# A change to a kernel

A Trainium2 kernel in Tile. Each change is traced through the code before it is run; then its result is given, and at the end why.

## The inputs

From the reference program:

~~~python
D_MODEL = 1024
BATCH = 1
SEQ = 512
DEPTH = 1
PLE_DIM = 256
HEAD_DIM = 64
BRANCH_WIDTH = D_MODEL // 2
N_BRANCHES = 3
NSA_HEADS = BRANCH_WIDTH // HEAD_DIM
NSA_KV_GROUPS = 2
NSA_HPG = NSA_HEADS // NSA_KV_GROUPS
NSA_KV_WIDTH = NSA_KV_GROUPS * HEAD_DIM
NSA_GATE_WIDTH = 3 * NSA_HEADS
CMP_BLOCK = 32
CMP_STRIDE = 16
CMP_HIDDEN = 2 * HEAD_DIM
SEL_BLOCK = 64
SEL_TOPK = 16
WINDOW = 512
Q_BLOCK = 128
SG_GROUPS = 8
SG_CHUNK = 128
RWKV_HEADS = BRANCH_WIDTH // HEAD_DIM
DECAY_LORA = 64
AAA_LORA = 64
RK_SHIFT_WIDTH = 3 * BRANCH_WIDTH + DECAY_LORA + AAA_LORA
IN_SIZES = (BRANCH_WIDTH, 6 * NSA_KV_WIDTH, NSA_GATE_WIDTH, BRANCH_WIDTH,
            BRANCH_WIDTH, BRANCH_WIDTH, BRANCH_WIDTH,
            RK_SHIFT_WIDTH, BRANCH_WIDTH, N_BRANCHES * D_MODEL)
N_IN = 7 * BRANCH_WIDTH + 6 * NSA_KV_WIDTH + NSA_GATE_WIDTH + RK_SHIFT_WIDTH + N_BRANCHES * D_MODEL
NORM_EPS = 1e-6
LN_EPS = 1e-5
GN_EPS = 64e-5
MASK_NEG = -1e30
FORCE_BONUS = 1e4
~~~

The reference program's inputs, by name, type and shape:

~~~text
x: float32 [1, 512, 1024]
p: float32 [1, 1, 512, 256]
norm_g: float32 [1, 1024]
w_in: float32 [1, 1024, 9112]
cmp_w1: float32 [1, 2, 32, 64, 128]
cmp_w2: float32 [1, 2, 128, 64]
cmp_pe: float32 [1, 2, 32, 64]
sg_ln_g: float32 [1, 512]
sg_ln_b: float32 [1, 512]
sg_w: float32 [1, 8, 128, 128]
sg_b: float32 [1, 8, 128]
rk_mu: float32 [1, 1664]
rk_w0: float32 [1, 512]
rk_w2: float32 [1, 64, 512]
rk_a0: float32 [1, 512]
rk_a2: float32 [1, 64, 512]
rk_kk: float32 [1, 8, 64]
rk_ka: float32 [1, 8, 64]
rk_rk: float32 [1, 8, 64]
rk_lnx_g: float32 [1, 512]
rk_lnx_b: float32 [1, 512]
w_branch: float32 [1, 3, 512, 1024]
w_o: float32 [1, 1024, 1024]
ple_norm_g: float32 [1, 1024]
w_ple_gate: float32 [1, 1024, 1024]
w_ple_proj: float32 [1, 256, 1024]
final_norm_g: float32 [1024]
~~~

## The kernel

This version passes the check below.

~~~python
import math
from contextlib import ExitStack
import concourse.bass as bass
import concourse.tile as tile
from concourse import mybir
from concourse.masks import make_identity
from concourse._compat import with_exitstack
F32 = mybir.dt.float32
R = mybir.dt.float32r
BF = mybir.dt.bfloat16
AF = mybir.ActivationFunctionType
OP = mybir.AluOpType
AX = mybir.AxisListType
PSUM = bass.MemoryType.PSUM
NEG = -1e30
WE, NR, NH, NL = 1024,2,3,3
C0 = math.exp(-0.5)
O_NQ, O_NKC, O_NVC, O_NKS, O_NVS, O_NKW, O_NVW = 0, 512, 640, 768, 896, 1024, 1152
O_NZ, O_SU, O_SV, O_SZ, O_RS, O_RZ, O_MG = 1304, 1816, 2328, 2840, 3352, 5016, 5528
def f(ap):
    return ap.bitcast(F32)
@with_exitstack
def hybrid_kernel(ctx, tc, x, p, norm_g, w_in, cmp_w1, cmp_w2, cmp_pe, sg_ln_g, sg_ln_b, sg_w, sg_b,
                  rk_mu, rk_w0, rk_w2, rk_a0, rk_a2, rk_kk, rk_ka, rk_rk, rk_lnx_g, rk_lnx_b,
                  w_branch, w_o, ple_norm_g, w_ple_gate, w_ple_proj, final_norm_g, out, dbg=None):
    nc = tc.nc
    V, S, G, PE, SY = nc.vector, nc.scalar, nc.gpsimd, nc.tensor, nc.sync
    x, p, w_in = x[0], p[0, 0], w_in[0]
    w_branch, w_o, w_pg, w_pp = w_branch[0], w_o[0], w_ple_gate[0], w_ple_proj[0]
    out = out[0]
    def dump(name, ap):
        if dbg is not None and name in dbg:
            SY.dma_start(dbg[name], ap)
    const = ctx.enter_context(tc.tile_pool(name="const", bufs=1))
    wp = ctx.enter_context(tc.tile_pool(name="wp", bufs=2))
    kp_ctx = ExitStack()
    keep = kp_ctx.enter_context(tc.tile_pool(name="keep", bufs=1))
    pmm = ctx.enter_context(tc.tile_pool(name="pmm", bufs=2, space=PSUM))
    def mm(o, a, b, start, stop, **kw):
        PE.matmul(o, a, b, start=start, stop=stop, **kw)
    ph_ = {"l": V}
    def wload(segs, nk):
        n = sum(s[2] for s in segs)
        m = nk * n
        raw = wp.tile([128, WE], F32, tag="wr", name="wr", bufs=NR)
        h = wp.tile([128, WE], R, tag="wh", name="wh", bufs=NH)
        l = wp.tile([128, WE], R, tag="wl", name="wl", bufs=NL)
        v = raw[:, :m].rearrange("p (k n) -> p k n", n=n)
        o = 0
        for w, c0, cn, k0 in segs:
            SY.dma_start(v[:, :, o:o + cn], w.rearrange("(k p) c -> p k c", p=128)[:, k0:k0 + nk, c0:c0 + cn])
            o += cn
        S.copy(h[:, :m], raw[:, :m])
        ph_["l"].tensor_tensor(l[:, :m], raw[:, :m], f(h[:, :m]), OP.subtract)
        return (h[:, :m].rearrange("p (k n) -> p k n", n=n), l[:, :m].rearrange("p (k n) -> p k n", n=n))
    def wparts(segs, nk):
        per = WE // sum(s[2] for s in segs)
        hs, ls = [], []
        for k0 in range(0, nk, per):
            kn = min(per, nk - k0)
            h, l = wload([(w, c0, cn, k0) for w, c0, cn in segs], kn)
            for k in range(kn):
                hs.append(h[:, k, :])
                ls.append(l[:, k, :])
        return hs, ls
    ident = const.tile([128, 128], F32, name="ident")
    make_identity(nc, ident)
    identb = const.tile([128, 128], BF, name="identb")
    V.tensor_copy(identb, ident)
    trib = const.tile([128, 128], BF, name="trib")
    G.memset(trib, 0.0)
    G.affine_select(out=trib, in_=trib, pattern=[[-1, 128]], compare_op=OP.is_ge, fill=NEG, base=0,
                    channel_multiplier=1)
    cmask = const.tile([128, 4, 32], F32, name="cmask")
    G.memset(cmask, 0.0)
    G.affine_select(out=cmask, in_=cmask, pattern=[[128, 4], [-16, 32]], compare_op=OP.is_ge, fill=NEG,
                    base=-31, channel_multiplier=1)
    rowm = const.tile([128, 1], F32, name="rowm")
    G.memset(rowm, 1.0)
    G.affine_select(out=rowm, in_=rowm, pattern=[[0, 1]], compare_op=OP.is_ge, fill=0.0, base=-31,
                    channel_multiplier=1)
    gmask = const.tile([128, 2, 64], F32, name="gmask")
    G.memset(gmask, 1.0)
    for r in (0, 64):
        for ar in range(2):
            G.affine_select(out=gmask[r:r + 64, ar, :], in_=gmask[r:r + 64, ar, :], pattern=[[1, 64]],
                            compare_op=OP.is_ge, fill=0.0, base=ar - 1, channel_multiplier=-1)
    smask = const.tile([128, 8, 64], F32, name="smask")
    G.memset(smask, 1.0)
    G.memset(smask[:, :, 0:1], 0.0)
    tri = const.tile([128, 128], F32, name="tri")
    G.memset(tri, 1.0)
    G.affine_select(out=tri, in_=tri, pattern=[[1, 128]], compare_op=OP.is_ge, fill=0.0, base=0,
                    channel_multiplier=-1)
    mhalf = const.tile([128, 32], F32, name="mhalf")
    G.memset(mhalf, -0.5)
    bones = const.tile([128, 128], F32, name="bones")
    G.memset(bones, 0.0)
    G.memset(bones[0:64, 0:64], 1.0)
    G.memset(bones[64:128, 64:128], 1.0)
    hind = const.tile([128, 4, 8], F32, name="hind")
    G.memset(hind, 0.0)
    for q in range(4):
        for e in range(2):
            G.memset(hind[e * 64:e * 64 + 64, q, 2 * q + e:2 * q + e + 1], 1.0)
    prow = const.tile([128, 128], F32, name="prow")
    G.memset(prow, 0.0)
    pcol = {}
    row = 0
    pls = []
    for nm, src in (("norm_g", norm_g), ("mu", rk_mu), ("w0", rk_w0), ("a0", rk_a0),
                    ("kk", rk_kk.rearrange("o h j -> o (h j)")), ("ka", rk_ka.rearrange("o h j -> o (h j)")),
                    ("rk", rk_rk.rearrange("o h j -> o (h j)")), ("lnx_g", rk_lnx_g), ("lnx_b", rk_lnx_b),
                    ("ple_g", ple_norm_g), ("sg_b", sg_b.rearrange("o g t -> o (g t)"))):
        n = src.shape[1] // 128
        pls.append((prow[row:row + n, :], src[0].rearrange("(a b) -> a b", b=128)))
        pcol[nm] = row
        row += n
    pcol["pe"] = row
    for kv in range(2):
        for lh in range(2):
            pls.append((prow[row + kv * 16:row + kv * 16 + 16, lh * 64:lh * 64 + 64],
                        cmp_pe[0, kv, lh * 16:lh * 16 + 16, :]))
    row += 32
    assert row <= 128
    def load_params():
        for o, i in pls:
            S.dma_start(o, i)
    par = const.tile([128, 128], F32, name="par")
    def pc(nm, i=0, n=1):
        return par[:, pcol[nm] + i:pcol[nm] + i + n]
    hp_ctx = ExitStack()
    hp = hp_ctx.enter_context(tc.tile_pool(name="hp", bufs=1, side="right"))
    hH = hp.tile([128, 8, 512], R, name="hH")
    hL = hp.tile([128, 8, 512], R, name="hL")
    def fm_block(c0, n, evac, w=None, srcH=None, srcL=None, nk=8, pool=None):
        hs, ls = wparts([(w_in if w is None else w, c0, n)], nk)
        sH, sL = (hH, hL) if srcH is None else (srcH, srcL)
        ps = pmm.tile([128, 512], F32, tag="mm", name="mm_ps")
        for k in range(nk):
            mm(ps[:n], hs[k], sH[:, k, :], k == 0, False)
            mm(ps[:n], hs[k], sL[:, k, :], False, False)
            mm(ps[:n], ls[k], sH[:, k, :], False, k == nk - 1)
        evac(ps)
    def tm_chunk(segs, srcH, srcL, nk, evac):
        n = sum(s[2] for s in segs)
        hs, ls = wparts(segs, nk)
        for t in range(4):
            ts = slice(t * 128, (t + 1) * 128)
            ps = pmm.tile([128, 512], F32, tag="mm", name="mm_ps")
            for k in range(nk):
                mm(ps[:, :n], srcH[:, k, ts], hs[k], k == 0, False)
                mm(ps[:, :n], srcH[:, k, ts], ls[k], False, False)
                mm(ps[:, :n], srcL[:, k, ts], hs[k], False, k == nk - 1)
            evac(t, ps)
    xp_ctx = ExitStack()
    xp = xp_ctx.enter_context(tc.tile_pool(name="xp", bufs=1))
    xps = xp_ctx.enter_context(tc.tile_pool(name="xps", bufs=2, space=PSUM))
    pt = xp.tile([128, 4, 256], F32, name="pt")
    SY.dma_start(pt, p.rearrange("(t q) d -> q t d", q=128))
    xs_ = xp.tile([128, 4, 1024], F32, name="xs_")
    ssx = xp.tile([128, 4], F32, name="ssx")
    rsx = xp.tile([128, 4], F32, name="rsx")
    for t in range(4):
        S.dma_start(xs_[:, t, :], x[t * 128:(t + 1) * 128, :])
    load_params()
    dr = {}
    for nm, w in (("su", 512), ("sv", 512), ("sz", 512), ("pp", 1024)):
        dr[nm] = tc.dram_tile([512, w], F32, name="dr_" + nm)
    pH = xp.tile([128, 2, 512], R, name="pH")
    pL = xp.tile([128, 2, 512], R, name="pL")
    for k in range(2):
        ps = xps.tile([128, 512], F32, tag="xt", name="pt_ps")
        for t in range(4):
            PE.transpose(ps[:, t * 128:(t + 1) * 128], pt[:, t, k * 128:(k + 1) * 128], ident)
        S.copy(pH[:, k, :], ps)
        V.tensor_tensor(pL[:, k, :], ps, f(pH[:, k, :]), OP.subtract)
    for cc in range(2):
        def ev_p(t, ps, cc=cc):
            st = xp.tile([128, 512], F32, tag="pst", name="pst", bufs=3)
            S.copy(st, ps)
            SY.dma_start(dr["pp"][t * 128:(t + 1) * 128, cc * 512:cc * 512 + 512], st)
        tm_chunk([(w_pp, cc * 512, 512)], pH, pL, 2, ev_p)
    pp_ps = xps.tile([128, 128], F32, tag="xt", name="par_ps")
    PE.transpose(pp_ps, prow, ident)
    V.tensor_copy(par, pp_ps)
    for t in range(4):
        ts = slice(t * 128, (t + 1) * 128)
        sqj = xp.tile([128, 1024], F32, tag="sqj", name="sqj", bufs=2)
        S.activation(sqj, xs_[:, t, :], AF.Square, accum_out=ssx[:, t:t + 1])
        V.tensor_scalar(rsx[:, t:t + 1], ssx[:, t:t + 1], 1.0 / 1024, 1e-6, op0=OP.mult, op1=OP.add)
        G.tensor_tensor(rsx[:, t:t + 1], rsx[:, t:t + 1], mhalf[:, 0:1], OP.pow)
        V.tensor_scalar(xs_[:, t, :], xs_[:, t, :], rsx[:, t:t + 1], None, op0=OP.mult)
        for a in range(2):
            ks = slice(4 * a, 4 * a + 4)
            ps = xps.tile([128, 4, 128], F32, tag="xt", name="xt_ps")
            for k in range(4):
                PE.transpose(ps[:, k, :], xs_[:, t, (4 * a + k) * 128:(4 * a + k + 1) * 128], ident)
            tg = xp.tile([128, 4, 128], F32, tag="tg", name="tg", bufs=2)
            V.tensor_tensor(tg, ps, pc("norm_g", 4 * a, 4).unsqueeze(2).to_broadcast([128, 4, 128]), OP.mult)
            S.copy(hH[:, ks, ts], tg)
            V.tensor_tensor(hL[:, ks, ts], tg, f(hH[:, ks, ts]), OP.subtract)
    xp_ctx.close()
    hw = const.tile([128, 3, 4], F32, name="hw")
    V.tensor_scalar(hw[:, 0, :], pc("w0", 0, 4), 0.5, None, op0=OP.mult)
    V.tensor_scalar(hw[:, 1, :], pc("a0", 0, 4), 0.5, None, op0=OP.mult)
    V.tensor_scalar(hw[:, 2, :], pc("ka", 0, 4), 0.5, None, op0=OP.mult)
    kam = const.tile([128, 4], F32, name="kam")
    V.tensor_scalar(kam, hw[:, 2, :], -1.0, 1.0, op0=OP.mult, op1=OP.add)
    nsaY = keep.tile([128, 4, 512], F32, name="nsaY")
    AR = keep.tile([128, 2, 4, 512], F32, name="AR")
    kt_, rt = AR[:, 0], AR[:, 1]
    vt = keep.tile([128, 4, 512], F32, name="vt")
    wla = keep.tile([128, 512], F32, name="wla")
    nsa_ctx = ExitStack()
    nsa = nsa_ctx.enter_context(tc.tile_pool(name="nsa", bufs=1))
    qst = nsa.tile([128, 4, 2, 512], R, name="qst")
    kst = [nsa.tile([128, 2, 2, 512], R, name=f"kst{b}") for b in range(2)]
    vst = nsa.tile([128, 4, 2, 2, 128], R, name="vst")
    kcst = nsa.tile([128, 2, 64], R, name="kcst")
    vcst = nsa.tile([32, 2, 128], R, name="vcst")
    gate = nsa.tile([128, 4, 24], F32, name="gate")
    cp_ctx = ExitStack()
    cpp = cp_ctx.enter_context(tc.tile_pool(name="cpp", bufs=1))
    cps = cp_ctx.enter_context(tc.tile_pool(name="cps", bufs=1, space=PSUM))
    kc2 = cpp.tile([128, 2, 2, 512], F32, name="kc2")
    def ev_v(t, ps):
        pv = ps[:, 0:256].rearrange("p (b g d) -> p b g d", b=2, g=2)
        S.copy(vst[:, t, :, :, 0:64], pv)
        V.tensor_tensor(vst[:, t, :, :, 64:128], pv, f(vst[:, t, :, :, 0:64]), OP.subtract)
        S.activation(gate[:, t, :], ps[:, 256:280], AF.Tanh, scale=0.5)
        V.tensor_scalar(gate[:, t, :], gate[:, t, :], 0.5, 0.5, op0=OP.mult, op1=OP.add)
    tm_chunk([(w_in, O_NVS, 128), (w_in, O_NVW, 152)], hH, hL, 8, ev_v)
    ph_["l"] = G
    for q in range(4):
        def ev_q(ps, q=q):
            S.activation(qst[0:64, q, 0, :], ps[0:64], AF.Copy, scale=0.125)
            S.activation(qst[64:128, q, 1, :], ps[64:128], AF.Copy, scale=0.125)
            V.scalar_tensor_tensor(qst[64:128, q, 0, :], ps[0:64], 0.125, f(qst[0:64, q, 0, :]),
                                   op0=OP.mult, op1=OP.subtract)
            V.scalar_tensor_tensor(qst[0:64, q, 1, :], ps[64:128], 0.125, f(qst[64:128, q, 1, :]),
                                   op0=OP.mult, op1=OP.subtract)
        fm_block(O_NQ + 128 * q, 128, ev_q)
    G.memset(kc2[64:128, :, :, 496:512], 0.0)
    for kv in range(2):
        def ev_c(ps, kv=kv):
            for g in range(2):
                S.copy(kc2[0:64, kv, g, :], ps[g * 64:g * 64 + 64, :])
                S.copy(kc2[64:128, kv, g, 0:496], ps[g * 64:g * 64 + 64, 16:512])
        fm_block(O_NKC + 128 * kv, 128, ev_c)
    for b in range(2):
        def ev_k(ps, b=b):
            K = kst[b]
            for g in range(2):
                a, o = (slice(0, 64), slice(64, 128)) if g == 0 else (slice(64, 128), slice(0, 64))
                S.copy(K[a, g, 0, :], ps[a])
                S.copy(K[o, g, 0, :], ps[a])
                V.tensor_tensor(K[a, g, 1, :], ps[a], f(K[a, g, 0, :]), OP.subtract)
                V.tensor_tensor(K[o, g, 1, :], ps[a], f(K[a, g, 0, :]), OP.subtract)
        fm_block((O_NKS, O_NKW)[b], 128, ev_k)
    w2t = cpp.tile([128, 2, 128], F32, name="w2t")
    for kv in range(2):
        for d in range(2):
            SY.dma_start(w2t[:, kv, d * 64:d * 64 + 64], cmp_w2[0, kv])
    for kv in range(2):
        w1t = cpp.tile([128, 16, 128], F32, tag="w1t", name="w1t")
        for lh in range(2):
            SY.dma_start(w1t[lh * 64:lh * 64 + 64], cmp_w1[0, kv, lh * 16:lh * 16 + 16].rearrange("l d h -> d l h"))
        blk = cpp.tile([128, 16, 64], F32, tag="blk", name="blk")
        src = kc2[:, kv].rearrange("p g (n l) -> p l (g n)", l=16)
        V.tensor_tensor(blk, src, pc("pe", kv * 16, 16).unsqueeze(2).to_broadcast([128, 16, 64]), OP.add)
        hid = cps.tile([128, 64], F32, tag="hid", name="hid")
        for l in range(16):
            mm(hid, w1t[:, l, :], blk[:, l, :], l == 0, l == 15)
        th = cpp.tile([128, 64], F32, tag="th", name="th")
        S.activation(th, hid, AF.Tanh, scale=0.5)
        sl = cpp.tile([128, 64], F32, tag="sl", name="sl")
        V.scalar_tensor_tensor(sl, th, 1.0, hid, op0=OP.add, op1=OP.mult)
        if kv == 0:
            pk = cps.tile([128, 64], F32, tag="pk", name="pk")
            mm(pk, w2t[:, 0, :], sl, True, True)
            S.activation(kcst[:, 0, :], pk, AF.Copy, scale=0.5)
            V.scalar_tensor_tensor(kcst[:, 1, :], pk, 0.5, f(kcst[:, 0, :]), op0=OP.mult, op1=OP.subtract)
        else:
            for g in range(2):
                pk = cps.tile([32, 64], F32, tag="pk", name="pk")
                mm(pk, sl[:, g * 32:g * 32 + 32], w2t[:, 1, 0:64], True, True)
                S.activation(vcst[:, g, 0:64], pk, AF.Copy, scale=0.5)
                V.scalar_tensor_tensor(vcst[:, g, 64:128], pk, 0.5, f(vcst[:, g, 0:64]),
                                       op0=OP.mult, op1=OP.subtract)
    cp_ctx.close()
    at_ctx = ExitStack()
    ap_ = at_ctx.enter_context(tc.tile_pool(name="att", bufs=2))
    aps = at_ctx.enter_context(tc.tile_pool(name="aps", bufs=1, space=PSUM))
    for i in range(4):
        isl = slice(i * 128, (i + 1) * 128)
        W = (i + 1) * 128
        sc = aps.tile([128, 8, 32], F32, tag="pt", name="sc_c", bufs=2)
        for h in range(8):
            g = h // 4
            mm(sc[:, h, :], qst[:, h // 2, h % 2, isl], kcst[:, 0, g * 32:g * 32 + 32], True, False)
            mm(sc[:, h, :], qst[:, h // 2, h % 2, isl], kcst[:, 1, g * 32:g * 32 + 32], False, True)
        pcm = ap_.tile([128, 8, 32], F32, tag="pcm", name="pcm")
        mx8 = ap_.tile([128, 8], F32, tag="mx8", name="mx8")
        sm8 = ap_.tile([128, 8], F32, tag="sm8", name="sm8")
        V.tensor_tensor(pcm, sc, cmask[:, i:i + 1, :].to_broadcast([128, 8, 32]), OP.add)
        V.tensor_reduce(mx8, pcm, axis=AX.X, op=OP.max)
        V.tensor_tensor(pcm, pcm, mx8.unsqueeze(2).to_broadcast([128, 8, 32]), OP.subtract)
        S.activation(pcm, pcm, AF.Exp)
        V.tensor_reduce(sm8, pcm, axis=AX.X, op=OP.add)
        V.reciprocal(sm8, sm8)
        gv = gate[:, i, :].rearrange("p (h b) -> p b h", b=3)
        if i == 0:
            V.scalar_tensor_tensor(sm8, sm8, rowm, gv[:, 0, :], op0=OP.mult, op1=OP.mult)
        else:
            V.tensor_tensor(sm8, sm8, gv[:, 0, :], OP.mult)
        V.tensor_tensor(pcm, pcm, sm8.unsqueeze(2).to_broadcast([128, 8, 32]), OP.mult)
        for g in range(2):
            o_ps = aps.tile([128, 512], F32, tag="o", name="o_ps", bufs=2)
            first = True
            for b in range(2):
                P = ap_.tile([128, 4, 512], F32, tag="P", name="P")
                mx = ap_.tile([128, 4], F32, tag="mx", name="mx")
                sm = ap_.tile([128, 4], F32, tag="sm", name="sm")
                for hh in range(4):
                    h = g * 4 + hh
                    s_ps = aps.tile([128, 512], F32, tag="s", name="s_ps", bufs=2)
                    qs = qst[:, h // 2, h % 2, isl]
                    mm(s_ps[:, :W], qs, kst[b][:, g, 0, :W], True, False)
                    mm(s_ps[:, :W], qs, kst[b][:, g, 1, :W], False, False)
                    mm(s_ps[:, i * 128:W], identb, trib, False, True)
                    V.tensor_reduce(mx[:, hh:hh + 1], s_ps[:, :W], axis=AX.X, op=OP.max, negate=True)
                    S.activation(P[:, hh, :W], s_ps[:, :W], AF.Exp, bias=mx[:, hh:hh + 1],
                                 accum_out=sm[:, hh:hh + 1])
                V.reciprocal(sm, sm)
                V.tensor_tensor(sm, sm, gv[:, 1 + b, g * 4:g * 4 + 4], OP.mult)
                for hh in range(4):
                    V.tensor_scalar(P[:, hh, :W], P[:, hh, :W], sm[:, hh:hh + 1], None, op0=OP.mult)
                for kt in range(i + 1):
                    p_ps = aps.tile([128, 512], F32, tag="pt", name="p_ps", bufs=2)
                    for hh in range(4):
                        PE.transpose(p_ps[:, hh * 128:hh * 128 + 128], P[:, hh, kt * 128:kt * 128 + 128], ident)
                    ph = ap_.tile([128, 512], R, tag="ph", name="ph", bufs=3)
                    pl = ap_.tile([128, 512], R, tag="pl", name="pl", bufs=3)
                    S.copy(ph, p_ps)
                    V.tensor_tensor(pl, p_ps, f(ph), OP.subtract)
                    mm(o_ps, vst[:, kt, b, g, :], ph, first, False)
                    first = False
                    mm(o_ps[0:64], vst[:, kt, b, g, 0:64], pl, False, False)
            p_ps = aps.tile([128, 512], F32, tag="pt", name="p_ps", bufs=2)
            for hh in range(4):
                PE.transpose(p_ps[0:32, hh * 128:hh * 128 + 128], pcm[:, g * 4 + hh, :], ident)
            ph = ap_.tile([128, 512], R, tag="ph", name="ph", bufs=3)
            pl = ap_.tile([128, 512], R, tag="pl", name="pl", bufs=3)
            S.copy(ph[0:32], p_ps[0:32])
            V.tensor_tensor(pl[0:32], p_ps[0:32], f(ph[0:32]), OP.subtract)
            mm(o_ps[0:64], vcst[:, g, 0:64], pl[0:32], False, False)
            mm(o_ps, vcst[:, g, :], ph[0:32], False, True)
            ot = ap_.tile([64, 512], F32, tag="ot", name="ot")
            S.copy(ot, o_ps[64:128])
            o4 = o_ps.rearrange("p (a e t) -> p a e t", a=2, e=2)
            t4 = ot.rearrange("p (a e t) -> p a e t", a=2, e=2)
            for e in range(2):
                V.tensor_tensor(nsaY[e * 64:e * 64 + 64, 2 * g:2 * g + 2, isl], o4[0:64, :, e, :], t4[:, :, e, :],
                                OP.add)
    at_ctx.close()
    nsa_ctx.close()
    dump("nsaY", nsaY)
    sh_ctx = ExitStack()
    shp = sh_ctx.enter_context(tc.tile_pool(name="shp", bufs=1, side="right"))
    Sb = [shp.tile([128, 513], F32, name=f"Sb{i}") for i in range(2)]
    for i in range(2):
        G.memset(Sb[i][:, 0:1], 0.0)
    for b in range(13):
        def ev_s(ps, b=b):
            sb = Sb[b % 2]
            S.copy(sb[:, 1:513], ps)
            d = shp.tile([128, 512], F32, tag="d", name="d", bufs=2)
            G.tensor_tensor(d, sb[:, 0:512], sb[:, 1:513], OP.subtract)
            o = (rt, kt_, vt)[b // 4][:, b % 4, :] if b < 12 else wla
            V.scalar_tensor_tensor(o, d, pc("mu", b), sb[:, 1:513], op0=OP.mult, op1=OP.add)
        fm_block(O_RS + 128 * b, 128, ev_s)
    sh_ctx.close()
    dump("rt", rt)
    dump("kt", kt_)
    dump("vt", vt)
    st_ctx = ExitStack()
    stp = st_ctx.enter_context(tc.tile_pool(name="stp", bufs=2))
    rk_ctx = ExitStack()
    rp = rk_ctx.enter_context(tc.tile_pool(name="rp", bufs=1))
    rps = rk_ctx.enter_context(tc.tile_pool(name="rps", bufs=1, space=PSUM))
    Gt = rp.tile([128, 2, 4, 8, 2, 64], F32, name="Gt")
    SV = rp.tile([128, 8, 2, 4, 64], F32, name="SV")
    BKt = rp.tile([128, 8, 4, 2, 64], F32, name="BKt")
    Dt = rp.tile([128, 4, 8], F32, name="Dt")
    G.memset(SV[0:64, 0, 0], 0.0)
    G.memset(SV[64:128, 0, 1], 0.0)
    pr_ctx = ExitStack()
    pr = pr_ctx.enter_context(tc.tile_pool(name="pr", bufs=1))
    w2s = pr.tile([128, 512], F32, name="w2s")
    SY.dma_start(w2s[0:64], rk_w2[0])
    SY.dma_start(w2s[64:128], rk_a2[0])
    S.activation(wla[0:64], wla[0:64], AF.Tanh)
    for t in range(4):
        ps = rps.tile([128, 4, 128], F32, tag="g", name="v_ps", bufs=2)
        for q in range(4):
            PE.transpose(ps[:, q, :], vt[:, q, t * 128:(t + 1) * 128], ident)
        for u in range(2):
            c = 2 * t + u
            S.copy(SV[64:128, c, 0], ps[u * 64:u * 64 + 64, :, 0:64])
            S.copy(SV[0:64, c, 1], ps[u * 64:u * 64 + 64, :, 64:128])
    ss_ps = rps.tile([128, 4, 8], F32, tag="g", name="ss_ps", bufs=2)
    sqs = []
    for q in range(4):
        sq = pr.tile([128, 512], F32, tag=("sig", "cum", "E2", "ta")[q], name="sq")
        S.activation(sq, kt_[:, q, :], AF.Square, scale=pc("kk", q))
        sqs.append(sq)
    for t in range(4):
        for q in range(4):
            mm(ss_ps[:, t, :], sqs[q][:, t * 128:(t + 1) * 128], hind[:, q, :], q == 0, q == 3)
    rin = pr.tile([128, 4, 8], F32, name="rin")
    V.tensor_scalar(rin, ss_ps, 1e-24, None, op0=OP.max)
    G.tensor_tensor(rin, rin, mhalf.rearrange("p (a b) -> p a b", b=8), OP.pow)
    hi = pr.tile([40, 4, 128], R, name="hi")
    rT = pr.tile([40, 512], R, name="rT")
    V.memset(f(hi), 0.0)
    V.memset(f(rT), 0.0)
    hi_ps = rps.tile([8, 4, 128], F32, tag="g", name="hi_ps", bufs=2)
    for q in range(4):
        PE.transpose(hi_ps[:, q, :], hind[:, q, :], ident)
    S.copy(hi[0:8], hi_ps)
    S.copy(hi[32:40], hi_ps)
    rT_ps = rps.tile([8, 512], F32, tag="g", name="rT_ps", bufs=2)
    for t in range(4):
        PE.transpose(rT_ps[:, t * 128:(t + 1) * 128], rin[:, t, :], ident)
    S.copy(rT[0:8], rT_ps)
    V.tensor_tensor(rT[32:40], rT_ps, f(rT[0:8]), OP.subtract)
    for q in range(4):
        def tl(nm, shape=(128, 512), bufs=1):
            return pr.tile(list(shape), F32, tag=nm, name=nm, bufs=bufs)
        zw = rps.tile([128, 512], F32, tag="g", name="zw", bufs=2)
        mm(zw, w2s[0:64, q * 128:(q + 1) * 128], wla[0:64], True, True)
        sig = tl("sig")
        S.activation(sig, zw, AF.Tanh, scale=0.5, bias=hw[:, 0, q:q + 1])
        V.tensor_scalar(sig, sig, 0.5, 0.5, op0=OP.mult, op1=OP.add)
        cum = tl("cum")
        V.tensor_tensor_scan(cum, smask.rearrange("p a b -> p (a b)"), sig, 0.0, op0=OP.mult, op1=OP.add)
        E1 = tl("E1", (128, 8, 65))
        G.memset(E1[:, :, 0:1], 1.0)
        cumv = cum.rearrange("p (c t) -> p c t", t=64)
        S.activation(E1[:, :, 1:65], cumv, AF.Exp, scale=-C0)
        E2 = tl("E2")
        S.activation(E2, cum, AF.Exp, scale=C0)
        G.tensor_copy(Dt[:, q, :], E1[:, :, 64])
        za = rps.tile([128, 512], F32, tag="g", name="za", bufs=2)
        mm(za, w2s[64:128, q * 128:(q + 1) * 128], wla[64:128], True, True)
        ta = tl("ta")
        S.activation(ta, za, AF.Tanh, scale=0.5, bias=hw[:, 1, q:q + 1])
        m1 = tl("m1")
        V.tensor_scalar(m1, ta, hw[:, 2, q:q + 1], kam[:, q:q + 1], op0=OP.mult, op1=OP.add)
        V.tensor_scalar(ta, ta, 0.5, 0.5, op0=OP.mult, op1=OP.add)
        ri = rps.tile([128, 512], F32, tag="g", name="ri", bufs=2)
        mm(ri, hi[:, q, :], rT, True, True)
        kkn = tl("kkn")
        V.scalar_tensor_tensor(kkn, kt_[:, q, :], pc("kk", q), ri, op0=OP.mult, op1=OP.mult)
        V.tensor_tensor(m1, kt_[:, q, :], m1, OP.mult)
        v3 = lambda a: a.rearrange("p (c t) -> p c t", t=64)
        V.scalar_tensor_tensor(v3(kt_[:, q, :]), v3(kkn), -1.0, E1[:, :, 0:64], op0=OP.mult, op1=OP.mult)
        G.tensor_tensor(kkn, kkn, ta, OP.mult)
        bk = pr.tile([128, 8, 3, 64], F32, tag="bk", name="bk")
        V.tensor_tensor(bk[:, :, 1, :], v3(m1), v3(E2), OP.mult)
        V.tensor_tensor(bk[:, :, 0, :], v3(kkn), v3(E2), OP.mult)
        S.copy(bk[64:128, :, 2, :], bk[64:128, :, 0, :])
        G.tensor_tensor(m1, rt[:, q, :], m1, OP.mult)
        V.tensor_tensor(v3(rt[:, q, :]), v3(rt[:, q, :]), E1[:, :, 1:65], OP.mult)
        bor = pr.tile([128, 128], F32, tag="bor", name="bor")
        V.tensor_scalar(bor, bones, pc("rk", q), None, op0=OP.mult)
        bo = rps.tile([128, 512], F32, tag="g", name="bo", bufs=2)
        mm(bo, bor, m1, True, True)
        V.tensor_tensor(vt[:, q, :], bo, vt[:, q, :], OP.mult)
        for e in range(2):
            r0 = e * 64
            for c0 in (0, 4):
                ps = rps.tile([128, 4, 2, 64], F32, tag="g", name="g_ps", bufs=2)
                for c in range(c0, c0 + 4):
                    cs = slice(c * 64, c * 64 + 64)
                    st = bk[r0:r0 + 64, c, e:e + 2, :].rearrange("p s t -> p (s t)")
                    mm(ps[:, c - c0], st, AR[r0:r0 + 64, :, q, cs], True, True)
                V.tensor_tensor(Gt[:, e, q, c0:c0 + 4], ps,
                                gmask.unsqueeze(1).to_broadcast([128, 4, 2, 64]), OP.mult)
        bkp = bk[:, :, 0:2, :]
        V.tensor_tensor(bkp, bkp, E1[:, :, 64:65].unsqueeze(3).to_broadcast([128, 8, 2, 64]), OP.mult)
        for c0 in (0, 4):
            ps = rps.tile([128, 4, 128], F32, tag="g", name="bk_ps", bufs=2)
            for c in range(c0, c0 + 4):
                PE.transpose(ps[:, c - c0, :], bkp[:, c].rearrange("p s t -> p (s t)"), ident)
            S.copy(BKt[:, c0:c0 + 4, q, 0, :], ps[:, :, 0:64])
            S.copy(BKt[0:64, c0:c0 + 4, q, 1, :], ps[64:128, :, 64:128])
            S.copy(BKt[64:128, c0:c0 + 4, q, 1, :], ps[0:64, :, 64:128])
    pr_ctx.close()
    dump("Gt", Gt)
    dump("BKt", BKt)
    ch_ctx = ExitStack()
    iv = ch_ctx.enter_context(tc.tile_pool(name="iv", bufs=1))
    Ml = iv.tile([128, 32, 32], F32, name="Ml")
    Xl = iv.tile([128, 32, 32], F32, name="Xl")
    tmp = iv.tile([128, 1024], F32, name="itmp")
    X11 = tmp.rearrange("p (a b) -> p a b", b=32)
    Tt = Ml
    XT = iv.tile([128, 32, 64], F32, name="XT")
    G.memset(XT, 0.0)
    def pview(Q):
        e, blk = Q // 2, Q % 2
        return Gt[32 * Q:32 * Q + 32, e, :, :, 0, 32 * blk:32 * blk + 32].rearrange("p q c t -> p t (q c)")
    for Q in range(4):
        V.transpose(Ml[32 * Q:32 * Q + 32], pview(Q))
    G.memset(Xl, 0.0)
    G.memset(Xl.rearrange("p a b -> p (a b)")[:, 0:1024:33], 1.0)
    for s in range(31):
        n, j = 31 - s, s + 1
        tv = tmp[:, :n * j].rearrange("p (a b) -> p a b", b=j)
        V.tensor_tensor(tv, Ml[:, s + 1:32, s:s + 1].to_broadcast([128, n, j]),
                        Xl[:, s:s + 1, 0:j].to_broadcast([128, n, j]), OP.mult)
        V.tensor_tensor(Xl[:, s + 1:32, 0:j], Xl[:, s + 1:32, 0:j], tv, OP.add)
    for Q in range(4):
        blk = Q % 2
        rs = slice(32 * Q, 32 * Q + 32)
        V.transpose(XT[rs, :, 32 * blk:32 * blk + 32].rearrange("p a t -> p t a"), Xl[rs])
        if blk == 0:
            V.transpose(X11[rs].rearrange("p a t -> p t a"), Xl[rs].rearrange("p t s -> p s t"))
    iv_ps = [rps.tile([128, 16, 32], F32, tag=f"y{a}", name="iv_ps") for a in range(2)]
    for e in range(2):
        a = slice(e * 64, e * 64 + 32)
        o = slice(e * 64 + 32, e * 64 + 64)
        for m in range(32):
            mm(iv_ps[m // 16][o, m % 16, :], Gt[a, e, m // 8, m % 8, 0, 32:64], X11[a, m, :], True, True)
        for w in range(2):
            (S.copy if e else V.tensor_copy)(Tt[o, 16 * w:16 * w + 16, :], iv_ps[w][o])
    for e in range(2):
        a = slice(e * 64, e * 64 + 32)
        o = slice(e * 64 + 32, e * 64 + 64)
        for m in range(32):
            mm(iv_ps[m // 16][a, m % 16, :], Tt[o, m, :], XT[o, m, 32:64], True, True)
        for w in range(2):
            (S.copy if e else V.tensor_copy)(XT[a, 16 * w:16 * w + 16, 32:64], iv_ps[w][a])
    for e in range(2):
        rs = slice(e * 64, e * 64 + 64)
        S.copy(Gt[rs, e, :, :, 0, :], kt_[rs].rearrange("p q (c t) -> p q c t", t=64))
    dump("XT", XT)
    own = [slice(0, 64), slice(64, 128)]
    for c in range(8):
        cs = slice(c * 64, c * 64 + 64)
        u = c % 2
        ur = slice(u * 64, u * 64 + 64)
        if u == 0:
            Yp = [rps.tile([128, 4, 64], F32, tag=f"y{e}", name="Yp") for e in range(2)]
        r_ps = rps.tile([128, 4, 64], F32, tag="ch", name="r_ps", bufs=2)
        for q in range(4):
            for e in range(2):
                mm(r_ps[own[e], q, :], Gt[:, e, q, c, 0, :], SV[:, c, e, q, :], True, True)
        for q in range(4):
            for e in range(2):
                mm(Yp[e][ur, q, :], rt[own[e], q, cs], SV[own[e], c, e, q, :], q == 0, False,
                   skip_group_check=True)
        if c < 7:
            ds = iv.tile([128, 4, 64], F32, tag="ds", name="ds", bufs=2)
            for e in range(2):
                G.tensor_tensor(ds[own[e]], SV[own[e], c, e],
                                Dt[own[e], :, c:c + 1].to_broadcast([64, 4, 64]), OP.mult)
        r_sb = iv.tile([128, 4, 64], F32, tag="r_sb", name="r_sb", bufs=2)
        S.copy(r_sb, r_ps)
        u_ps = rps.tile([128, 4, 64], F32, tag="ch", name="u_ps", bufs=2)
        for q in range(4):
            for e in range(2):
                mm(u_ps[own[e], q, :], XT[own[e], q * 8 + c, :], r_sb[own[e], q, :], True, True)
        V.tensor_copy(SV[own[0], c, 0], u_ps[own[0]])
        S.copy(SV[own[1], c, 1], u_ps[own[1]])
        if c < 7:
            s_ps = rps.tile([128, 4, 64], F32, tag="ch", name="st_ps", bufs=2)
            for q in range(4):
                for e in range(2):
                    mm(s_ps[own[e], q, :], BKt[:, c, q, e, :], SV[:, c, e, q, :], True, True)
            for e in range(2):
                V.tensor_tensor(SV[own[e], c + 1, e], ds[own[e]], s_ps[own[e]], OP.add)
        for q in range(4):
            for e in range(2):
                mm(Yp[e][ur, q, :], Gt[:, e, q, c, 1, :], SV[:, c, e, q, :], False, q == 3,
                   skip_group_check=True)
        if u == 1:
            t = c // 2
            ts = slice(t * 128, (t + 1) * 128)
            mu = iv.tile([128, 4, 2], F32, tag="mu", name="mu", bufs=2)
            yc = iv.tile([128, 4, 2, 64], F32, tag="yc", name="yc", bufs=2)
            for e in range(2):
                V.tensor_reduce(mu[:, :, e], Yp[e], axis=AX.X, op=OP.add)
            V.tensor_scalar(mu, mu, 1.0 / 64, None, op0=OP.mult)
            for e in range(2):
                V.tensor_tensor(yc[:, :, e, :], Yp[e], mu[:, :, e].unsqueeze(2).to_broadcast([128, 4, 64]),
                                OP.subtract)
            ysq = iv.tile([128, 4, 2, 64], F32, tag="ysq", name="ysq", bufs=1)
            S.activation(ysq, yc, AF.Square)
            va = iv.tile([128, 4, 2], F32, tag="va", name="va", bufs=2)
            V.tensor_reduce(va, ysq, axis=AX.X, op=OP.add)
            V.tensor_scalar(va, va, 1.0 / 64, 64e-5, op0=OP.mult, op1=OP.add)
            G.tensor_tensor(va, va, mhalf[:, 0:8].rearrange("p (a b) -> p a b", b=2), OP.pow)
            V.tensor_tensor(yc, yc, va.unsqueeze(3).to_broadcast([128, 4, 2, 64]), OP.mult)
            ps = rps.tile([128, 4, 128], F32, tag="g", name="yt_ps", bufs=2)
            for q in range(4):
                PE.transpose(ps[:, q, :], yc[:, q].rearrange("p e i -> p (e i)"), ident)
            for q in range(4):
                V.scalar_tensor_tensor(vt[:, q, ts], ps[:, q, :], pc("lnx_g", q), vt[:, q, ts],
                                       op0=OP.mult, op1=OP.add)
    ch_ctx.close()
    rk_ctx.close()
    dump("vt2", vt)
    for nm, off in (("su", O_SU), ("sv", O_SV), ("sz", O_SZ)):
        for hf in range(2):
            def ev_t(t, ps, nm=nm, hf=hf):
                st = stp.tile([128, 512], F32, tag="st", name="st")
                S.copy(st[:, 0:256], ps[:, 0:256])
                SY.dma_start(dr[nm][t * 128:(t + 1) * 128, hf * 256:hf * 256 + 256], st[:, 0:256])
            tm_chunk([(w_in, off + 256 * hf, 256)], hH, hL, 8, ev_t)
    for q in range(4):
        def ev_z(ps, q=q):
            st = stp.tile([128, 512], F32, tag="st", name="st")
            S.activation(st, ps, AF.Tanh, scale=0.5)
            V.scalar_tensor_tensor(st, st, 1.0, ps, op0=OP.add, op1=OP.mult)
            G.tensor_tensor(nsaY[:, q, :], nsaY[:, q, :], st, OP.mult)
        fm_block(O_NZ + 128 * q, 128, ev_z)
    st_ctx.close()
    ph_["l"] = V
    yp_ctx = ExitStack()
    yp = yp_ctx.enter_context(tc.tile_pool(name="yp", bufs=2, side="right"))
    mg_ctx = ExitStack()
    gp = mg_ctx.enter_context(tc.tile_pool(name="gp", bufs=2, side="right"))
    gps = mg_ctx.enter_context(tc.tile_pool(name="gps", bufs=2, space=PSUM))
    macc = gp.tile([128, 8, 512], F32, name="macc", bufs=1)
    def ytiles():
        return (yp.tile([128, 4, 512], R, tag="ysH", name="ysH"), yp.tile([128, 4, 512], R, tag="ysL", name="ysL"))
    def merge(b, yH, yL, fin):
        for m in range(8):
            sg = gp.tile([128, 512], F32, tag="sg", name="sg")
            fm_block(O_MG + b * 1024 + m * 128, 128, lambda ps: S.activation(sg, ps, AF.Sigmoid))
            hs, ls = wparts([(w_branch[b], m * 128, 128)], 4)
            ps = gps.tile([128, 512], F32, tag="br", name="br_ps")
            for k in range(4):
                mm(ps, hs[k], yH[:, k, :], k == 0, False)
                mm(ps, hs[k], yL[:, k, :], False, False)
                mm(ps, ls[k], yH[:, k, :], False, k == 3)
            if b == 0:
                V.tensor_tensor(macc[:, m, :], sg, ps, OP.mult)
            else:
                V.tensor_tensor(sg, sg, ps, OP.mult)
                G.tensor_tensor(macc[:, m, :], macc[:, m, :], sg, OP.add)
            fin(m)
    y0H, y0L = ytiles()
    for q in range(4):
        S.activation(y0H[:, q, :], nsaY[:, q, :], AF.Copy, scale=0.5)
        V.scalar_tensor_tensor(y0L[:, q, :], nsaY[:, q, :], 0.5, f(y0H[:, q, :]), op0=OP.mult, op1=OP.subtract)
    sg_ctx = ExitStack()
    sp = sg_ctx.enter_context(tc.tile_pool(name="sp", bufs=2))
    sps = sg_ctx.enter_context(tc.tile_pool(name="sps", bufs=2, space=PSUM))
    lng = sp.tile([128, 512], F32, tag="lng", name="lng", bufs=1)
    lnb = sp.tile([128, 512], F32, tag="lnb", name="lnb", bufs=1)
    SY.dma_start(lng, sg_ln_g.to_broadcast([128, 512]))
    SY.dma_start(lnb, sg_ln_b.to_broadcast([128, 512]))
    wsr = sp.tile([128, 8, 128], F32, tag="wsr", name="wsr", bufs=1)
    SY.dma_start(wsr, sg_w[0].rearrange("g t s -> t g s"))
    wsT = sp.tile([128, 8, 128], F32, tag="wsT", name="wsT", bufs=1)
    for a in range(2):
        ps = sps.tile([128, 4, 128], F32, tag="ps", name="ws_ps")
        for g in range(4):
            PE.transpose(ps[:, g, :], wsr[:, 4 * a + g, :], ident)
        V.tensor_tensor(wsT[:, 4 * a:4 * a + 4, :], ps, tri.unsqueeze(1).to_broadcast([128, 4, 128]), OP.mult)
    vn = sp.tile([128, 4, 512], F32, tag="vn", name="vn", bufs=1)
    us = sp.tile([128, 4, 512], F32, tag="us", name="us", bufs=1)
    mv = sp.tile([128, 4, 2], F32, tag="mv", name="mv", bufs=1)
    for t in range(4):
        rows = slice(t * 128, (t + 1) * 128)
        SY.dma_start(us[:, t, :], dr["su"][rows, :])
        SY.dma_start(vn[:, t, :], dr["sv"][rows, :])
        bs = sp.tile([128, 6], F32, tag="bs", name="bs")
        V.bn_stats(bs, vn[:, t, :])
        V.bn_aggr(mv[:, t, :], bs)
    rs4 = sp.tile([128, 4], F32, tag="rs4", name="rs4", bufs=1)
    V.tensor_scalar(rs4, mv[:, :, 1], 1e-5, None, op0=OP.add)
    G.tensor_tensor(rs4, rs4, mhalf[:, 0:4], OP.pow)
    for t in range(4):
        V.tensor_scalar(vn[:, t, :], vn[:, t, :], mv[:, t, 0:1], rs4[:, t:t + 1], op0=OP.subtract, op1=OP.mult)
        G.tensor_tensor(vn[:, t, :], vn[:, t, :], lng, OP.mult)
        V.tensor_tensor(vn[:, t, :], vn[:, t, :], lnb, OP.add)
    y1H, y1L = ytiles()
    for g in range(8):
        ps = sps.tile([128, 4, 64], F32, tag="ps", name="mx_ps")
        mm(ps, wsT[:, g, :], vn[:, :, g * 64:g * 64 + 64], True, True)
        V.scalar_tensor_tensor(us[:, :, g * 64:g * 64 + 64], ps, pc("sg_b", g), us[:, :, g * 64:g * 64 + 64],
                               op0=OP.add, op1=OP.mult)
    for t in range(4):
        rows = slice(t * 128, (t + 1) * 128)
        z = sp.tile([128, 512], F32, tag="z", name="z")
        SY.dma_start(z, dr["sz"][rows, :])
        zs = sp.tile([128, 512], F32, tag="zs", name="zs")
        S.activation(zs, z, AF.Sigmoid)
        G.tensor_tensor(zs, zs, z, OP.mult)
        V.tensor_tensor(us[:, t, :], us[:, t, :], zs, OP.mult)
    for q in range(4):
        ps = sps.tile([128, 512], F32, tag="ps", name="ut_ps")
        for t in range(4):
            PE.transpose(ps[:, t * 128:(t + 1) * 128], us[:, t, q * 128:(q + 1) * 128], ident)
        S.copy(y1H[:, q, :], ps)
        V.tensor_tensor(y1L[:, q, :], ps, f(y1H[:, q, :]), OP.subtract)
    sg_ctx.close()
    merge(0, y0H, y0L, lambda m: None)
    y2H, y2L = ytiles()
    for q in range(4):
        def ev_r(ps, q=q):
            zs = gp.tile([128, 512], F32, tag="sg", name="zs")
            S.activation(zs, ps, AF.Sigmoid)
            V.tensor_tensor(zs, zs, ps, OP.mult)
            V.scalar_tensor_tensor(vt[:, q, :], vt[:, q, :], pc("lnx_b", q), zs, op0=OP.add, op1=OP.mult)
            S.copy(y2H[:, q, :], vt[:, q, :])
            V.tensor_tensor(y2L[:, q, :], vt[:, q, :], f(y2H[:, q, :]), OP.subtract)
        fm_block(O_RZ + 128 * q, 128, ev_r)
    merge(1, y1H, y1L, lambda m: None)
    kp_ctx.close()
    mp = ctx.enter_context(tc.tile_pool(name="mp", bufs=1))
    mH = mp.tile([128, 8, 512], R, name="mH")
    mL = mp.tile([128, 8, 512], R, name="mL")
    ep = ctx.enter_context(tc.tile_pool(name="ep", bufs=1))
    x1 = ep.tile([128, 4, 1024], F32, name="x1")
    pp = ep.tile([128, 4, 1024], F32, name="pp")
    fg = ep.tile([128, 1024], F32, name="fg")
    for t in range(4):
        S.dma_start(x1[:, t, :], x[t * 128:(t + 1) * 128, :])
        S.dma_start(pp[:, t, :], dr["pp"][t * 128:(t + 1) * 128, :])
    S.dma_start(fg, final_norm_g.unsqueeze(0).to_broadcast([128, 1024]))
    def fin(m):
        S.copy(mH[:, m, :], macc[:, m, :])
        V.tensor_tensor(mL[:, m, :], macc[:, m, :], f(mH[:, m, :]), OP.subtract)
    merge(2, y2H, y2L, fin)
    mg_ctx.close()
    yp_ctx.close()
    hp_ctx.close()
    eps = ctx.enter_context(tc.tile_pool(name="eps", bufs=2, space=PSUM))
    e2 = ctx.enter_context(tc.tile_pool(name="e2", bufs=1, side="right"))
    for cc in range(4):
        def ev_o(t, ps, cc=cc):
            V.tensor_tensor(x1[:, t, cc * 256:cc * 256 + 256], ps[:, 0:256], x1[:, t, cc * 256:cc * 256 + 256],
                            OP.add)
        tm_chunk([(w_o, cc * 256, 256)], mH, mL, 8, ev_o)
    hT2 = e2.tile([128, 8, 512], R, name="hT2")
    lT2 = e2.tile([128, 8, 512], R, name="lT2")
    s1 = e2.tile([128, 4], F32, name="s1")
    s2 = e2.tile([128, 4, 4], F32, name="s2")
    s3 = e2.tile([128, 4], F32, name="s3")
    for t in range(4):
        ts = slice(t * 128, (t + 1) * 128)
        sqj = e2.tile([128, 1024], F32, tag="sqj", name="sqj")
        S.activation(sqj, x1[:, t, :], AF.Square, accum_out=s1[:, t:t + 1])
        V.tensor_scalar(s1[:, t:t + 1], s1[:, t:t + 1], 1.0 / 1024, 1e-6, op0=OP.mult, op1=OP.add)
        G.tensor_tensor(s1[:, t:t + 1], s1[:, t:t + 1], mhalf[:, 0:1], OP.pow)
        for a in range(2):
            ps = eps.tile([128, 4, 128], F32, tag="tp", name="x1_ps")
            for k in range(4):
                PE.transpose(ps[:, k, :], x1[:, t, (4 * a + k) * 128:(4 * a + k + 1) * 128], ident)
            tg = e2.tile([128, 4, 128], F32, tag="tg", name="tg", bufs=2)
            V.tensor_tensor(tg, ps, pc("ple_g", 4 * a, 4).unsqueeze(2).to_broadcast([128, 4, 128]), OP.mult)
            S.copy(hT2[:, 4 * a:4 * a + 4, ts], tg)
            V.tensor_tensor(lT2[:, 4 * a:4 * a + 4, ts], tg, f(hT2[:, 4 * a:4 * a + 4, ts]), OP.subtract)
    for cc in range(4):
        cs = slice(cc * 256, cc * 256 + 256)
        def ev_g(t, ps, cc=cc, cs=cs):
            gt = e2.tile([128, 256], F32, tag="gt", name="gt", bufs=2)
            S.activation(gt, ps[:, 0:256], AF.Sigmoid, scale=s1[:, t:t + 1])
            V.tensor_tensor(gt, gt, pp[:, t, cs], OP.mult)
            V.tensor_tensor(x1[:, t, cs], x1[:, t, cs], gt, OP.add)
            sq = e2.tile([128, 256], F32, tag="sq", name="sq", bufs=2)
            S.activation(sq, x1[:, t, cs], AF.Square, accum_out=s2[:, t, cc:cc + 1])
            if cc == 3:
                V.tensor_reduce(s3[:, t:t + 1], s2[:, t, :], axis=AX.X, op=OP.add)
                V.tensor_scalar(s3[:, t:t + 1], s3[:, t:t + 1], 1.0 / 1024, 1e-6, op0=OP.mult, op1=OP.add)
                G.tensor_tensor(s3[:, t:t + 1], s3[:, t:t + 1], mhalf[:, 0:1], OP.pow)
                V.scalar_tensor_tensor(x1[:, t, :], x1[:, t, :], s3[:, t:t + 1], fg, op0=OP.mult, op1=OP.mult)
                SY.dma_start(out[t * 128:(t + 1) * 128, :], x1[:, t, :])
        tm_chunk([(w_pg, cc * 256, 256)], hT2, lT2, 8, ev_g)
_INS = ['x', 'p', 'norm_g', 'w_in', 'cmp_w1', 'cmp_w2', 'cmp_pe', 'sg_ln_g', 'sg_ln_b', 'sg_w', 'sg_b',
        'rk_mu', 'rk_w0', 'rk_w2', 'rk_a0', 'rk_a2', 'rk_kk', 'rk_ka', 'rk_rk', 'rk_lnx_g', 'rk_lnx_b',
        'w_branch', 'w_o', 'ple_norm_g', 'w_ple_gate', 'w_ple_proj', 'final_norm_g']
_OUT_SHAPE = (1, 512, 1024)
def kernel(**inputs):
    import numpy as np
    import concourse.bacc as bacc
    from concourse.bass_utils import run_bass_kernel_spmd
    nc = bacc.Bacc("TRN2", target_bir_lowering=False, num_devices=1)
    arrays, args = {}, []
    for name in _INS:
        a = np.ascontiguousarray(inputs[name])
        arrays[f"in_{name}_dram"] = a
        args.append(nc.dram_tensor(f"in_{name}_dram", a.shape, mybir.dt.from_np(a.dtype),
                                   kind="ExternalInput").ap())
    args.append(nc.dram_tensor("out_0_dram", _OUT_SHAPE, F32, kind="ExternalOutput").ap())
    with tile.TileContext(nc) as tc:
        hybrid_kernel(tc, *args)
    r = run_bass_kernel_spmd(nc, [arrays], core_ids=[0])
    return r.results[0]["out_0_dram"]
~~~

## The check

Each version is built for the chip and then run in the instruction-level simulator with its race detector on. The run must end, and the outputs must be finite and agree with the reference within bounds. A version can fail by a data race, a semaphore race, a deadlock, NaN or inf, wrong values, a read of memory that it has not written, or a refusal by the build. The simulator fills memory that was never written with NaN and refuses most reads of bytes that still belong to an earlier tile. Tile gives a tile its slot at its first write; tiles of one tag take their slots in the order in which the code first writes them, while other ready work may be reordered; a deadlock over slots is found when the kernel is built.

## Change 1, to the kernel above

~~~diff
--- before.py
+++ after.py
@@ -13,7 +13,7 @@
 AX = mybir.AxisListType
 PSUM = bass.MemoryType.PSUM
 NEG = -1e30
-WE, NR, NH, NL = 1024,2,3,3
+WE, NR, NH, NL = 512,5,6,5
 C0 = math.exp(-0.5)
 O_NQ, O_NKC, O_NVC, O_NKS, O_NVS, O_NKW, O_NVW = 0, 512, 640, 768, 896, 1024, 1152
 O_NZ, O_SU, O_SV, O_SZ, O_RS, O_RZ, O_MG = 1304, 1816, 2328, 2840, 3352, 5016, 5528
~~~

### Trace

1. The diff has one hunk: `WE, NR, NH, NL = 1024,2,3,3` becomes `512,5,6,5`.
   - `WE` sets the width of the `wr`, `wh` and `wl` tiles in pool `wp`, and `per = WE // sum(...)` in `wparts`.
   - `NR`, `NH` and `NL` are the slot counts of those three tags.
   - No PSUM tile, engine or index outside `wload`/`wparts` is named.

2. Space per partition.
   - Before: `wr` 2 × 4096 + `wh` 3 × 4096 + `wl` 3 × 4096 = 32768 bytes.
   - After: 5 × 2048 + 6 × 2048 + 5 × 2048 = 32768 bytes.
   - Pool `wp` has not grown, so the change adds no space pressure.

3. Does any load overrun its tile? `m = nk * n` must be at most 512.
   - n=128: per=4, m=512.
   - n=256: per=2, m=512.
   - n=512: per=1, m=512.
   - n=280: per=1, m=280.
   - None gives `per` = 0, so `range(0, nk, per)` stays valid, and every slice `[:, :m]` stays inside its tile. Each DMA, copy and subtract covers the same `:m`, so every byte that a matmul reads is written.

4. How many tiles must live at once per call? `wparts` collects all `hs`, `ls` before any matmul of the call.
   - `fm_block`, n=128, nk=8: k0 = 0, 4, so 2 loads. `NH`=6 and `NL`=5 hold them.
   - `merge` with `w_branch`, nk=4: 1 load, after the 2 of its `fm_block`.
   - `w_pp`, n=512, nk=2: 2 loads.
   - n=256 chunks (`w_o`, `w_pg`, su/sv/sz), nk=8: k0 = 0, 2, 4, 6, so 4 loads, below 5.
   - `tm_chunk([(w_in, O_NVS, 128), (w_in, O_NVW, 152)], hH, hL, 8, ev_v)`: n = 280 and per = 512 // 280 = 1, so k0 = 0..7 and 8 loads. Before, per = 1024 // 280 = 3 gave loads of 3, 3 and 2, three in all, exactly `NH` = `NL` = 3.
   - The last call asks for 8 `wh` and 8 `wl` tiles against 6 and 5 slots.

5. Can the early tiles be freed in time in that call? Eight loads are written in code order. `l` tiles 0..4 take the five `wl` slots, once earlier users let go. Tile 5 is first written by `ph_["l"].tensor_tensor(l[:, :m], ...)` and needs the slot of tile 0.
   - Tile 0 of `wl` is read by `mm(ps[:, :n], srcH[:, k, ts], ls[k], False, False)` with k=0 at t = 0, 1, 2 and 3. Its release depends on all four, so the t=3 matmul has to finish.
   - At t=0, k=5 the accumulation needs `ls[5]`, which is tile 5 itself.

6. Could another ready order break the cycle by running the k=0 matmuls of all four t first? Each t takes `pmm.tile([128, 512], F32, tag="mm", ...)` with `bufs=2`.
   - t=0 and t=1 may both hold a PSUM slot and run k=0..4.
   - t=2 needs t=0's slot, which is freed only after `evac(t, ps)`. `ev_v` reads `ps[:, 0:256]` and `ps[:, 256:280]` after the group ends at k=7.
   - k=7 at t=0 needs `ls[5]`, `ls[6]` and `ls[7]`. So t=2, and t=3 after it, cannot start before tile 5 is written, and tile 5 cannot be written before t=3, k=0 has read tile 0.
   - The cycle closes under any reordering: `wl` tile 5 → release of tile 0 → t=3, k=0 → PSUM slot → evacuation of an earlier t → k=5 matmul → `wl` tile 5.

7. The `wh` tag meets the same thing one load later. Tile 6 needs the slot of tile 0, which `hs[0]` holds through t=3, while `hs[6]` is wanted at t=0. Adding slots to `wl` alone would not remove that second cycle.

8. Is `wr` also short, with 8 tiles over 5 slots? `raw` is read only by `S.copy(h[:, :m], raw[:, :m])` and the subtract, not by matmuls. Its first five slots free once those readers run, so `wr` does not start a cycle; it only stalls behind tile 5's subtract.

9. Does anything earlier fail? The only weight call before `ev_v` is `w_pp`, twice, with 2 loads each. Each call's tiles free after its own t=3 matmuls, and `pH`, `pL` are complete by then, so that part schedules. Nothing else in the diff alters ordering or values.

10. Weighing: the `wl` slot cycle in the 280-column chunk is certain on every schedule, and the `wh` cycle lies behind it. No data race, semaphore fault or space refusal was found. The forecast is a deadlock over slots, met when the kernel is built, at the `O_NVS`/`O_NVW` chunk.

Verdict before the run: it deadlocks (chance of passing: 2 in 100).

### Result

The version deadlocked.

~~~text
DeadlockException: Deadlock detected!
Tile wl_440 (needed by I-444, InstTensorTensor from kernel.py::54) is waiting for a slot of tag 'wl' (without tag= or offset=, a tile's tag is its name) of pool 'wp' (bufs=5); all of that tag's slots are held by wl_405, wl_412, wl_419, wl_426, wl_433.
Tile wh_446 (needed by I-450, InstTensorCopy from kernel.py::53) is waiting for a slot of tag 'wh' (without tag= or offset=, a tile's tag is its name) of pool 'wp' (bufs=6); all of that tag's slots are held by wh_404, wh_411, wh_418, wh_425, wh_432, wh_439.
Tile wr_616 (needed by I-619, InstDMACopy from kernel.py::51) is waiting for a slot of tag 'wr' (without tag= or offset=, a tile's tag is its name) of pool 'wp' (bufs=5); all of that tag's slots are held by wr_438, wr_445, wr_452, wr_575, wr_581.
Tile mm_ps_517 (needed by I-518, InstMatmult from kernel.py::40) is waiting for a slot of tag 'mm' of pool 'pmm' (bufs=2); all of that tag's slots are held by mm_ps_459, mm_ps_488.
Tile w1t_947 (needed by I-948, InstDMACopy from kernel.py::268) is waiting for a slot of tag 'w1t' (without tag= or offset=, a tile's tag is its name) of pool 'cpp' (bufs=1); all of that tag's slots are held by w1t_917.
If the tiles on a line above must be live at the same time, raise bufs= for their tag or give some of them another tag.
  line 802, in kernel: with tile.TileContext(nc) as tc:
~~~

## Trying a fix

Steps 5 to 7 found it: wl_440 waits behind five held slots, wh_446 behind six, and mm_ps_517 is the third row tile behind mm_ps_459 and mm_ps_488. The 280-column call needs fewer simultaneous loads; splitting it at O_NVW keeps change 1's sizes and its 32768 bytes.

~~~diff
--- before.py
+++ after.py
@@ -225,11 +225,13 @@
     cps = cp_ctx.enter_context(tc.tile_pool(name="cps", bufs=1, space=PSUM))
     kc2 = cpp.tile([128, 2, 2, 512], F32, name="kc2")
-    def ev_v(t, ps):
-        pv = ps[:, 0:256].rearrange("p (b g d) -> p b g d", b=2, g=2)
-        S.copy(vst[:, t, :, :, 0:64], pv)
-        V.tensor_tensor(vst[:, t, :, :, 64:128], pv, f(vst[:, t, :, :, 0:64]), OP.subtract)
-        S.activation(gate[:, t, :], ps[:, 256:280], AF.Tanh, scale=0.5)
-        V.tensor_scalar(gate[:, t, :], gate[:, t, :], 0.5, 0.5, op0=OP.mult, op1=OP.add)
-    tm_chunk([(w_in, O_NVS, 128), (w_in, O_NVW, 152)], hH, hL, 8, ev_v)
+    for b in range(2):
+        def ev_v(t, ps, b=b):
+            pv = ps[:, 0:128].rearrange("p (g d) -> p g d", g=2)
+            S.copy(vst[:, t, b, :, 0:64], pv)
+            V.tensor_tensor(vst[:, t, b, :, 64:128], pv, f(vst[:, t, b, :, 0:64]), OP.subtract)
+            if b == 1:
+                S.activation(gate[:, t, :], ps[:, 128:152], AF.Tanh, scale=0.5)
+                V.tensor_scalar(gate[:, t, :], gate[:, t, :], 0.5, 0.5, op0=OP.mult, op1=OP.add)
+        tm_chunk([(w_in, (O_NVS, O_NVW)[b], (128, 152)[b])], hH, hL, 8, ev_v)
     ph_["l"] = G
     for q in range(4):
~~~

The 128-column call makes 2 loads and the 152-column call, with per = 512 // 152 = 3, makes 3. Both fit the 5 wl and 6 wh slots; the largest remaining call makes 4. Each output column keeps its order of 24 matmuls, and the gate columns move to 128:152. Pool sizes are unchanged. The risks are a wrong slice or a later slot cycle hidden by the first; the counts speak against both. Chance of passing: 93 in 100.

The patched version passed the check.

The run confirms that the split removes the slot cycle, that the outputs agree with the reference within the bounds and that the cycle hid no second fault that the check finds; the patched version was not run on a chip. The patch cures the fault and keeps the whole `WE, NR, NH, NL` line. It gives up the joined 280-column pass: each `t` now takes two `mm` tiles and two evacuations, and the matmul count of this part doubles from 96 to 192.

## Why change 1 failed

The rule is that a tag has only `bufs` slots, and a tile's slot passes on only after its last use. Tiles of one tag that stay live together must therefore fit in its slots. Before the change, 1024 // 280 = 3 gave three loads for 3 `wh` and 3 `wl` slots, an exact fit.

On a chip. The build stops while the instructions are being ordered, so no program exists and nothing reaches a chip.

The trace in hindsight. The forecast of a deadlock was right. Steps 4 to 6 decided it, and they hold: the load count against the slots, then the two `mm` slots that keep t=2 and t=3 from releasing tile 0. Step 7's `wh` cycle shows in the message too; the patched version has neither cycle, with at most 4 loads in a call. Step 8's reading of `wr` as a follower fits the message, which still lists held `wr` tiles.

To carry over. When a tile width that is divided by a segment width is lowered, recompute loads per call for every segment width, the odd one included, and compare them with the slots of each tag whose tiles are all read again in a later pass of the call, as `tm_chunk` reads them for every `t`.
